# A change to a kernel

A Trainium2 kernel in Tile. Each change is traced through the code before it is run; then its result is given, and at the end why.

## The inputs

From the reference program:

~~~python
D_MODEL = 1024
BATCH = 1
SEQ = 1024
DEPTH = 2
CHUNK = 64
RW_HEAD_DIM = 64
RW_WIDTH = D_MODEL // 2
RW_HEADS = RW_WIDTH // RW_HEAD_DIM
DECAY_LORA = 64
AAA_LORA = 64
AT_HEAD_DIM = 64
AT_WIDTH = D_MODEL // 2
AT_HEADS = AT_WIDTH // AT_HEAD_DIM
LEFT_CHUNKS = 8
BAND_CHUNKS = LEFT_CHUNKS + 1
REL_CLIP = 2 * CHUNK
SG_CHUNK = 128
SG_WIDTH = D_MODEL
SG_GROUPS = 8
SG_GROUP_DIM = SG_WIDTH // SG_GROUPS
SHIFT_WIDTH = 3 * RW_WIDTH + DECAY_LORA + AAA_LORA
EVEN_IN = SHIFT_WIDTH + RW_WIDTH + 4 * AT_WIDTH
EVEN_MIX = RW_WIDTH + AT_WIDTH
ODD_IN = 3 * SG_WIDTH
RMS_EPS = 1e-6
LN_EPS = 1e-5
GN_EPS = 64e-5
NEG_INF = -1e30
kernel_name = "hybrid_rwkv7_chunkattn_gmlp_encoder"
_first_inputs = setup_inputs
_narrow_inputs = setup_inputs
~~~

The reference program's inputs, by name, type and shape:

~~~text
x: float32 [1, 1024, 1024]
norm_g: float32 [2, 1024]
w_in_e: float32 [1, 1024, 4224]
shift_mu: float32 [1, 1664]
rw_w0: float32 [1, 512]
rw_w2: float32 [1, 64, 512]
rw_a0: float32 [1, 512]
rw_a2: float32 [1, 64, 512]
rw_kk: float32 [1, 512]
rw_ka: float32 [1, 512]
rw_rk: float32 [1, 8, 64]
rw_lnx_g: float32 [1, 512]
rw_lnx_b: float32 [1, 512]
att_bias: float32 [1, 8, 257]
w_out_e: float32 [1, 1024, 1024]
w_in_o: float32 [1, 1024, 3072]
sg_ln_g: float32 [1, 1024]
sg_ln_b: float32 [1, 1024]
sg_w: float32 [1, 8, 128, 128]
sg_b: float32 [1, 8, 128]
w_out_o: float32 [1, 1024, 1024]
final_g: float32 [1024]
~~~

## The kernel

This version passes the check below. Parts that the changes do not touch are left out, as marked.

~~~python
from contextlib import ExitStack
import concourse.bass as bass
import concourse.tile as tile
from concourse import bass_utils, mybir
from concourse.masks import make_identity
from concourse._compat import with_exitstack
F32 = mybir.dt.float32
F32R = mybir.dt.float32r
I32 = mybir.dt.int32
BF16 = mybir.dt.bfloat16
AF = mybir.ActivationFunctionType
ALU = mybir.AluOpType
AX = mybir.AxisListType
PSUM = bass.MemoryType.PSUM
DRAM = bass.MemoryType.DRAM
P = 128
T = 1024
D = 1024
KO = 8
NPAIR = 4
C = 64
NPRE = 2
LEAD = 6
PFB = 10
SQB = 2
SLB = 1
SQT = 'bv'
SQTB = 2
VO = 0
YH = 0
YL = 1
XSB = 5
HTB = 3
WP = 0
YP = 1
LATE = 1
NPO = 1
QP = 48
FILLS = [5] * 4 + [3] * 4
QA = 12
QB = [120, 24, 24, 24]
QC = [[8, 8, 8]] * 4
W0SCALE = 0.6065306597126334
def f32(ap):
    return ap.bitcast(F32)
def rsqrt_small(nc, pool, out, v, tag):
    shp = list(v.shape)
    t = pool.tile(shp, F32, tag=tag, name="rsq_t")
    nc.vector.tensor_single_scalar(out.bitcast(I32), v.bitcast(I32), 1, op=ALU.arith_shift_right)
    nc.vector.tensor_scalar(out.bitcast(I32), out.bitcast(I32), -1, 0x5F3759DF, op0=ALU.mult, op1=ALU.add)
    if shp[1] == 1:
        h = pool.tile(shp, F32, tag=tag + "h", name="rsq_h")
        nc.vector.tensor_single_scalar(h, v, -0.5, op=ALU.mult)
    for _ in range(3):
# ... lines 55 to 61 left out
def trunk_kernel(
    ctx, tc, x, norm_g, w_in_e, shift_mu, rw_w0, rw_w2, rw_a0, rw_a2, rw_kk, rw_ka, rw_rk,
    rw_lnx_g, rw_lnx_b, att_bias, w_out_e, w_in_o, sg_ln_g, sg_ln_b, sg_w, sg_b,
    w_out_o, final_g, out, dbg=None,
):
# ... lines 67 to 69 left out
    cp = ctx.enter_context(tc.tile_pool(name="const", bufs=1))
    dr = ctx.enter_context(tc.tile_pool(name="dram", bufs=1, space=DRAM))
    xp = ctx.enter_context(tc.tile_pool(name="xn", bufs=1, side="right"))
    pf_ = ExitStack()
    fl = pf_.enter_context(tc.tile_pool(name="fl", bufs=1, side="right"))
    ident = cp.tile([P, P], F32, name="ident")
    make_identity(nc, ident)
    gmask = cp.tile([P, P], F32, name="gmask")
    nc.vector.memset(gmask, 1.0)
# ... lines 79 to 84 left out
    rows = [
        (norm_g.rearrange("a (r c) -> (a r) c", c=P), 16),
# ... lines 87 to 95 left out
    ]
    nrow = sum(n for _, n in rows)
    pi = ExitStack()
    ca = pi.enter_context(tc.tile_pool(name="ca", bufs=1))
    p0_ = ExitStack()
    p0 = p0_.enter_context(tc.tile_pool(name="p0", bufs=1))
    prow = ca.tile([P, P], F32, name="prow")
    bones = ca.tile([P, P], F32R, name="bones")
    nc.gpsimd.memset(prow, 0.0)
    nc.gpsimd.memset(prow[0:64, 0:64], 1.0)
    nc.gpsimd.memset(prow[64:128, 64:128], 1.0)
    nc.gpsimd.tensor_copy(bones, prow)
    nc.gpsimd.memset(prow, 0.0)
    ones = ca.tile([P, 1], F32, name="ones")
    nc.gpsimd.memset(ones, 1.0)
    smask = ca.tile([P, 8, 64], F32, name="smask")
    nc.gpsimd.memset(smask, 1.0)
    nc.gpsimd.memset(smask[:, :, 0:1], 0.0)
    o = 0
    offs = []
    for ap, n in rows:
        offs.append(o)
        o += n
    def load_params():
        for (ap, n), o in zip(rows, offs):
            nc.sync.dma_start(prow[o:o + n, :], ap)
        w2a2 = p0.tile([P, 512], F32, name="w2a2")
        nc.sync.dma_start(w2a2[0:64, :], rw_w2[0])
        nc.sync.dma_start(w2a2[64:128, :], rw_a2[0])
        lw_ = p0.tile([P, 512], F32R, name="lw_")
        nc.gpsimd.tensor_copy(w2s[0:64], w2a2[0:64])
        nc.gpsimd.tensor_copy(a2s[64:128], w2a2[64:128])
        nc.gpsimd.tensor_tensor(lw_[0:64], w2a2[0:64], f32(w2s[0:64]), op=ALU.subtract)
        nc.gpsimd.tensor_tensor(lw_[64:128], w2a2[64:128], f32(a2s[64:128]), op=ALU.subtract)
        nc.gpsimd.tensor_copy(w2s[64:128], lw_[0:64])
        nc.gpsimd.tensor_copy(a2s[0:64], lw_[64:128])
    par = cp.tile([P, nrow], F32, name="par")
    O_G, O_MU, O_W0, O_A0, O_KK, O_KA, O_RK, O_LG, O_LB, O_SG = offs
    def col(off, j):
        return par[:, off + j:off + j + 1]
    w2s = ca.tile([P, 512], F32R, name="w2s")
    a2s = ca.tile([P, 512], F32R, name="a2s")
    omm = cp.tile([P, 13], F32, name="omm")
    hw0 = cp.tile([P, 4], F32, name="hw0")
    ha0 = cp.tile([P, 4], F32, name="ha0")
    hka = cp.tile([P, 4], F32, name="hka")
    oka = cp.tile([P, 4], F32, name="oka")
    hlg = cp.tile([P, 4], F32, name="hlg")
    hlb = cp.tile([P, 4], F32, name="hlb")
    hsg = cp.tile([P, 8], F32, name="hsg")
    hrk = cp.tile([P, 4], F32, name="hrk")
    def derive():
        nc.vector.tensor_scalar(omm, par[:, O_MU:O_MU + 13], -1.0, 1.0, op0=ALU.mult, op1=ALU.add)
        for dst, off in ((hw0, O_W0), (ha0, O_A0), (hka, O_KA), (hrk, O_RK), (hlg, O_LG), (hlb, O_LB)):
            nc.vector.tensor_single_scalar(dst, par[:, off:off + 4], 0.5, op=ALU.mult)
        nc.vector.tensor_single_scalar(hsg, par[:, O_SG:O_SG + 8], 0.5, op=ALU.mult)
        nc.vector.tensor_scalar(oka, par[:, O_KA:O_KA + 4], -0.5, 1.0, op0=ALU.mult, op1=ALU.add)
    def dtile(name, shape):
        return dr.tile(shape, F32, name=name)
# ... lines 155 to 166 left out
    def load_w(wp, src, c0, n=P, bufs=2, rp=None):
        wh = wp.tile([P, KO, n], F32R, tag="wh", name="wh", bufs=bufs)
        wl = wp.tile([P, KO, n], F32R, tag="wl", name="wl", bufs=bufs)
        src = src[:, c0:c0 + n].rearrange("(k p) c -> p k c", p=P)
        for i in range(2):
            ks = slice(4 * i, 4 * i + 4)
            raw = (rp or wp).tile([P, 4, n], F32, tag="wraw", name="wraw", bufs=2)
            nc.sync.dma_start(raw, src[:, ks])
            nc.scalar.copy(wh[:, ks], raw)
            nc.gpsimd.tensor_tensor(wl[:, ks], raw, f32(wh[:, ks]), op=ALU.subtract)
        return wh, wl
    def run(steps):
        for _ in steps:
            pass
    class Fill:
        def __init__(self):
            self.steps, self.mark, self.fresh = None, None, False
            self.order = mybir.DependencyInfo(mybir.DependencyClass.NoSync, mybir.DependencyReason.SCHED_ONLY)
        def pump(self, n, mark):
            self.mark, self.fresh = mark, True
            for _ in range(n):
                next(self.steps, None)
            self.mark = None
        def __call__(self, inst, start):
            if self.mark is not None and (self.fresh or start):
                tc.add_manual_dep(inst.ins, self.mark.ins.name, self.order, reason="issue order")
                self.fresh = False
    fill = Fill()
    def mm3_steps(ps, ah, al, bh, bl, nk=KO):
        for k in range(nk):
            fill(nc.tensor.matmul(ps, lhsT=ah(k), rhs=bh(k), start=(k == 0), stop=False), k == 0)
            yield
            fill(nc.tensor.matmul(ps, lhsT=ah(k), rhs=bl(k), start=False, stop=False), False)
            yield
            fill(nc.tensor.matmul(ps, lhsT=al(k), rhs=bh(k), start=False, stop=(k == nk - 1)), False)
            if k < nk - 1:
                yield
    def mm3(*args):
        run(mm3_steps(*args))
    xH = xp.tile([P, KO, T], F32R, tag="xH", name="xH")
    xL = xp.tile([P, KO, T], F32R, tag="xL", name="xL")
    pw = ExitStack()
    wp = pw.enter_context(tc.tile_pool(name="wts", bufs=2, side="right"))
    pa = ExitStack()
    ps_acc = pa.enter_context(tc.tile_pool(name="ps_acc", bufs=2, space=PSUM))
    pr = ExitStack()
    ps_m = pr.enter_context(tc.tile_pool(name="ps_m", bufs=2, space=PSUM))
    ps_zy = pr.enter_context(tc.tile_pool(name="ps_zy", bufs=1, space=PSUM))
    ps_u = pr.enter_context(tc.tile_pool(name="ps_u", bufs=1, space=PSUM))
    ps_s = pr.enter_context(tc.tile_pool(name="ps_s", bufs=1, space=PSUM))
    ps_x = pr.enter_context(tc.tile_pool(name="ps_x", bufs=1, space=PSUM))
    def rms_scale(pool, xt, xs):
        ssq = pool.tile([P, 1], F32, tag="ssq", name="ssq", bufs=3)
        rstd = pool.tile([P, 1], F32, tag="rstd", name="rstd", bufs=3)
        sq = xs if xs is not xt else pool.tile([P, D], BF16, tag="junk", name="junk", bufs=2)
        nc.scalar.activation(sq, xt, AF.Square, accum_out=ssq)
        nc.vector.tensor_scalar(ssq, ssq, 1.0 / D, 1e-6, op0=ALU.mult, op1=ALU.add)
        rsqrt_small(nc, pool, rstd, ssq, "rsq0")
        nc.vector.tensor_scalar_mul(xs, xt, rstd)
    def norm_t(psp, tag, xss, goff, xH, xL, hf):
        sl = slice(hf * 512, hf * 512 + 512)
        for c in range(KO):
            pst = psp.tile([P, 4, P], F32, tag=tag, name="pst")
            for i in range(4):
                nc.tensor.transpose(pst[:, i], xss[i][:, c * P:(c + 1) * P], ident)
            pf = pst.rearrange("p a b -> p (a b)")
            nc.scalar.activation(xH[:, c, sl], pf, AF.Copy, scale=col(goff, c))
            nc.vector.scalar_tensor_tensor(
                xL[:, c, sl], pf, col(goff, c), f32(xH[:, c, sl]), op0=ALU.mult, op1=ALU.subtract)
    xt0 = [p0.tile([P, D], F32, tag="xt", name="xt", bufs=8) for _ in range(8)]
    for t in range(4):
        nc.sync.dma_start(xt0[t], x[t * P:(t + 1) * P, :])
    load_params()
    w_lora = load_w(wp, w_in_e[0], 1536)
    for t in range(4, 8):
        nc.sync.dma_start(xt0[t], x[t * P:(t + 1) * P, :])
    psp = ps_zy.tile([P, P], F32, tag="zy", name="psp")
    nc.tensor.transpose(psp, prow, ident)
    nc.vector.tensor_copy(par, psp[:, 0:nrow])
    derive()
    for hf in range(2):
        for xt in xt0[4 * hf:4 * hf + 4]:
            rms_scale(p0, xt, xt)
        norm_t(ps_m, "m", xt0[4 * hf:4 * hf + 4], O_G, xH, xL, hf)
    p0_.close()
    def proj_cm(*args, **kw):
        run(proj_steps(*args, **kw))
    def proj_steps(src, c0, evac, w=None, step=512):
        wh, wl = w or load_w(wp, src, c0)
        for hf in range(2):
            ps = ps_acc.tile([P, 512], F32, tag="acc", name="acc")
            for o in range(0, 512, step):
                sl = slice(hf * 512 + o, hf * 512 + o + step)
                yield from mm3_steps(ps[:, o:o + step], lambda k: wh[:, k, :], lambda k: wl[:, k, :],
                                     lambda k: xH[:, k, sl], lambda k: xL[:, k, sl])
                if o + step < 512:
                    yield
            evac(ps, hf)
            yield
    pcs = cp.tile([P, 16, 4], F32, name="pcs")
    ra = pi.enter_context(tc.tile_pool(name="ra", bufs=2, reuse_waits="tile"))
    def shifted(dsts, j):
        prev = [None]
        def evac(ps, hf):
            tm = ra.tile([P, 513], F32, tag="tm", name="tm", bufs=2)
            nc.scalar.activation(tm[:, 1:513], ps, AF.Copy, scale=col(O_MU, j))
            if hf == 0:
                nc.gpsimd.memset(tm[:, 0:1], 0.0)
            else:
                nc.gpsimd.tensor_copy(tm[:, 0:1], prev[0][:, 512:513])
            prev[0] = tm
            nc.vector.scalar_tensor_tensor(
                dsts[hf], ps, omm[:, j:j + 1], tm[:, 0:512], op0=ALU.mult, op1=ALU.add)
        return evac
    def gate_evac(dst):
        def evac(ps, hf):
            gt = fl.tile([P, 2, 512], F32, tag="gt", name="gt", bufs=2)
            nc.scalar.activation(gt[:, 0], ps, AF.Tanh, scale=0.5)
            nc.vector.scalar_tensor_tensor(gt[:, 1], gt[:, 0], 1.0, ps, op0=ALU.add, op1=ALU.mult)
            nc.sync.dma_start(dst[:, hf * 512:hf * 512 + 512], gt[:, 1])
        return evac
    xw = ra.tile([P, T], F32R, tag="xw", name="xw", bufs=1)
    xa = ra.tile([P, T], F32R, tag="xa", name="xa", bufs=1)
    xl = ra.tile([P, T], F32R, tag="xl", name="xl", bufs=1)
    wad = [ra.tile([P, 512], F32, tag="lw", name="wad", bufs=2) for _ in range(2)]
    sh_wad = shifted(wad, 12)
    def lora_evac(ps, hf):
        sh_wad(ps, hf)
        sl = slice(hf * 512, hf * 512 + 512)
        w, a = wad[hf][0:64], wad[hf][64:128]
        nc.scalar.activation(w, w, AF.Tanh)
        nc.scalar.copy(xw[0:64, sl], w)
        nc.scalar.copy(xa[64:128, sl], a)
        nc.gpsimd.tensor_tensor(xl[0:64, sl], w, f32(xw[0:64, sl]), op=ALU.subtract)
        nc.gpsimd.tensor_tensor(xl[64:128, sl], a, f32(xa[64:128, sl]), op=ALU.subtract)
        nc.gpsimd.tensor_copy(xw[64:128, sl], w)
        nc.gpsimd.tensor_copy(xa[0:64, sl], a)
    proj_cm(w_in_e[0], 1536, lora_evac, w_lora)
    BIG = 1e30
    sk = dr.tile([8, P, 512], F32, name="sk")
    bQ_d = [dr.tile([P, 256], F32, name=f"bQ_d{h}") for h in range(8)]
    bTap = lambda h: bass.AP(sk.tensor, sk.offset + 128 + h * P * 512, [[511, P], [1, 256]])
    def att_tables():
        ab = ra.tile([8, 257], F32, tag="tb", name="ab", bufs=3)
        nc.sync.dma_start(ab, att_bias[0])
        ext = ra.tile([8, 384], F32, tag="tb", name="ext", bufs=3)
        nc.vector.memset(ext, 0.0)
        nc.vector.tensor_scalar(ext[:, 0:257], ab, ab[:, 256:257], -1.0, op0=ALU.subtract, op1=ALU.mult)
        nc.sync.dma_start(sk[:, :, 0:384], ext.unsqueeze(1).to_broadcast([8, P, 384]))
        for h in range(8):
            bt_ = ra.tile([P, 256], F32, tag="tb", name="bt_", bufs=3)
            nc.sync.dma_start(bt_, bTap(h))
            nc.vector.memset(bt_[64:128, 0:64], BIG)
            pt = ps_u.tile([P, 256], F32, tag="uy", name="pt")
            nc.tensor.transpose(pt[:, 128:256], bt_[:, 0:128], ident)
            nc.tensor.transpose(pt[:, 0:128], bt_[:, 128:256], ident)
            bq_ = ra.tile([P, 256], F32, tag="tb", name="bq_", bufs=3)
            nc.scalar.copy(bq_, pt)
            nc.sync.dma_start(bQ_d[h], bq_)
    wT_d = dr.tile([P, 2, 8, P], F32, name="wT_d")
    Rb_d = dr.tile([P, 8, P], F32, name="Rb_d")
    def spatial_tables():
        for g in range(0, 8, 2):
            tb = lambda shape, dt=F32: ra.tile(shape, dt, tag="tb", name="tb", bufs=3)
            sw = tb([P, 2, P])
            nc.sync.dma_start(sw, sg_w[0, g:g + 2].rearrange("g i j -> i g j"))
            pt = ps_u.tile([P, 2, P], F32, tag="uy", name="pt")
            for i in range(2):
                nc.tensor.transpose(pt[:, i], sw[:, i], ident)
            wT = tb([P, 2, P])
            nc.scalar.copy(wT, pt)
# ... lines 338 to 341 left out
            wTl = tb([P, 2, P])
            nc.gpsimd.tensor_tensor(wTl, wT, f32(wTh), op=ALU.subtract)
            nc.sync.dma_start(wT_d[:, 1, g:g + 2], wTl)
            psr = ps_u.tile([1, 2, P], F32, tag="uy", name="psr")
# ... lines 346 to 352 left out
            psR = ps_u.tile([P, 2, P], F32, tag="uy", name="psR")
# ... lines 354 to 357 left out
            nc.sync.dma_start(Rb_d[:, g:g + 2], Rb)
    c3 = lambda t_: t_.rearrange("p (a b) -> p a b", b=64)
    for p in range(NPAIR):
        rT = [ra.tile([P, 512], F32, tag="rT", name="rT", bufs=4) for _ in range(2)]
        kT = [ra.tile([P, 512], F32, tag="kT", name="kT", bufs=4) for _ in range(2)]
        vT = [ra.tile([P, 512], F32, tag="vT", name="vT", bufs=4) for _ in range(2)]
        proj_cm(w_in_e[0], 512 + p * P, shifted(kT, 4 + p))
        proj_cm(w_in_e[0], p * P, shifted(rT, p))
        proj_cm(w_in_e[0], 1024 + p * P, shifted(vT, 8 + p))
        rs = ra.tile([P, T], F32, tag="rs", name="rs", bufs=1)
        for hf in range(2):
            sq = ra.tile([P, 512], F32, tag=SQT, name="sq", bufs=SQTB)
            nc.scalar.activation(sq, kT[hf], AF.Square, scale=col(O_KK, p))
            psn = ps_m.tile([P, 512], F32, tag="m", name="psn")
            sqh = ra.tile([P, 512], F32R, tag="sqh", name="sqh", bufs=SQB)
            nc.scalar.activation(sqh, kT[hf], AF.Square, scale=col(O_KK, p))
            sql = ra.tile([P, 512], F32R, tag="sql", name="sql", bufs=SLB)
            nc.vector.tensor_tensor(sql, sq, f32(sqh), op=ALU.subtract)
            nc.tensor.matmul(psn, lhsT=bones, rhs=sqh, start=True, stop=False)
            nc.tensor.matmul(psn, lhsT=bones, rhs=sql, start=False, stop=True)
            nc.vector.tensor_single_scalar(rs[:, hf * 512:hf * 512 + 512], psn, 1e-24, op=ALU.max)
        nc.scalar.activation(rs, rs, AF.Ln)
        nc.scalar.activation(rs, rs, AF.Exp, scale=-0.5)
        for hf in range(2):
            tsl = slice(hf * 512, hf * 512 + 512)
            psl = slice(p * P, p * P + P)
            r, k, v = rT[hf], kT[hf], vT[hf]
            psw = ps_m.tile([P, 512], F32, tag="m", name="psw")
            nc.tensor.matmul(psw, lhsT=w2s[:, psl], rhs=xw[:, tsl], start=True, stop=False)
            nc.tensor.matmul(psw, lhsT=w2s[0:64, psl], rhs=xl[0:64, tsl], start=False, stop=True)
            lw = ra.tile([P, 512], F32, tag="lw", name="lw", bufs=2)
            nc.scalar.activation(lw, psw, AF.Tanh, scale=0.5, bias=hw0[:, p:p + 1])
            nc.vector.tensor_scalar(lw, lw, -0.5 * W0SCALE, -0.5 * W0SCALE, op0=ALU.mult, op1=ALU.add)
            cs = ra.tile([P, 512], F32, tag="cs", name="cs", bufs=2)
            nc.vector.tensor_tensor_scan(
                cs, smask.rearrange("p a b -> p (a b)"), lw, 0.0, op0=ALU.mult, op1=ALU.add)
            e1 = ra.tile([P, 8, 65], F32, tag="e1", name="e1", bufs=2)
            nc.gpsimd.memset(e1[:, :, 0:1], 1.0)
            nc.scalar.activation(e1[:, :, 1:65], c3(cs), AF.Exp)
            em = ra.tile([P, 512], F32, tag="em", name="em", bufs=2)
            nc.scalar.activation(em, cs, AF.Exp, scale=-1.0)
            nc.gpsimd.tensor_copy(pcs[:, 8 * hf:8 * hf + 8, p], e1[:, :, 64])
            psa = ps_m.tile([P, 512], F32, tag="m", name="psa")
            nc.tensor.matmul(psa, lhsT=a2s[:, psl], rhs=xa[:, tsl], start=True, stop=False)
            nc.tensor.matmul(psa, lhsT=a2s[64:128, psl], rhs=xl[64:128, tsl], start=False, stop=True)
            ta = ra.tile([P, 512], F32, tag="ta", name="ta", bufs=2)
            nc.scalar.activation(ta, psa, AF.Tanh, scale=0.5, bias=ha0[:, p:p + 1])
            km = ra.tile([P, 512], F32, tag="km", name="km", bufs=2)
            nc.vector.tensor_scalar(km, ta, hka[:, p:p + 1], oka[:, p:p + 1], op0=ALU.mult, op1=ALU.add)
            nc.vector.tensor_scalar(ta, ta, 0.5, 0.5, op0=ALU.mult, op1=ALU.add)
            nc.gpsimd.tensor_tensor(km, km, k, op=ALU.mult)
            kn = ra.tile([P, 512], F32, tag="kn", name="kn", bufs=2)
            nc.vector.scalar_tensor_tensor(kn, k, col(O_KK, p), rs[:, tsl], op0=ALU.mult, op1=ALU.mult)
            ar = ra.tile([P, 8, P], F32, tag="ar", name="ar", bufs=2)
            bk = ra.tile([P, 8, P], F32, tag="bk", name="bk", bufs=2)
# ... lines 413 to 421 left out
            kmh = ra.tile([P, 512], F32R, tag="sqh", name="kmh", bufs=SQB)
            nc.scalar.copy(kmh, km)
            kml = ra.tile([P, 512], F32R, tag="sql", name="kml", bufs=SLB)
            nc.gpsimd.tensor_tensor(kml, km, f32(kmh), op=ALU.subtract)
            psb = ps_m.tile([P, 512], F32, tag="m", name="psb")
            nc.tensor.matmul(psb, lhsT=bones, rhs=kmh, start=True, stop=False)
            mark = nc.tensor.matmul(psb, lhsT=bones, rhs=kml, start=False, stop=True)
            b_ = ra.tile([P, 512], F32, tag="bv", name="bv", bufs=2)
# ... lines 430 to 432 left out
            psv = ps_m.tile([P, 512], F32, tag="m", name="psv")
            for i in range(4):
                nc.tensor.transpose(psv[:, i * P:(i + 1) * P], v[:, i * P:(i + 1) * P], ident)
            vt = ra.tile([P, 4, P], F32, tag="vt", name="vt", bufs=2)
            nc.scalar.copy(vt.rearrange("p a b -> p (a b)"), psv)
# ... lines 438 to 445 left out
    re_ = pe.enter_context(tc.tile_pool(name="re", bufs=1, reuse_waits="tile"))
    rb = p2.enter_context(tc.tile_pool(name="rb", bufs=1, side="right", reuse_waits="tile"))
    quart = [dict() for _ in range(4)]
    Sst = [rb.tile([P, 4, P], F32, name=f"S{i}") for i in range(2)]
    for i in range(2):
        nc.gpsimd.memset(Sst[i], 0.0)
    def stage_a(q):
# ... lines 453 to 456 left out
        def rest(cg, bk, g, bt, uv):
            c0 = 4 * q + 2 * cg
            for i in range(2):
                nc.gpsimd.tensor_tensor(
                    bk[:, :, i, :], bk[:, :, i, :], pcs[:, c0 + i, :].unsqueeze(2).to_broadcast([P, 4, P]), op=ALU.mult)
            for pj in range(2):
                pst = ps_m.tile([P, 4, P], F32, tag="m", name="pst")
                for j in range(2):
                    for i in range(2):
                        nc.tensor.transpose(pst[:, 2 * j + i], bk[:, 2 * pj + j, i, :], ident)
                nc.scalar.copy(bt[:, 2 * pj:2 * pj + 2].rearrange("p j i t -> p (j i) t"), pst)
                psk = ps_m.tile([64, 2, 2, P], F32, tag="m", name="psk")
                for i in range(2):
                    for j in range(2):
                        for h in range(2):
                            hs = slice(64 * h, 64 * h + 64)
                            nc.tensor.matmul(psk[:, i, j, hs], lhsT=g[64:128, 2 * pj + j, i, h, 0:64],
                                             rhs=uv[64:128, i, 2 * pj + j, hs], start=True, stop=True)
                nc.scalar.copy(uv[0:64, :, 2 * pj:2 * pj + 2, :], psk)
        for cg in range(2):
            o = 4 * q + 2 * cg
            uv = rq.tile([P, 2, 4, P], F32, tag="uv", name="uv", bufs=2)
            ar = rq.tile([P, 4, 2, P], F32, tag="ar", name="ar", bufs=2)
            bk = (rb if q == 0 and cg else re_).tile(
# ... lines 481 to 486 left out
            g = rq.tile([P, 4, 2, 2, P], F32, tag="G", name="G", bufs=2)
            bt = rq.tile([P, 4, 2, P], F32, tag="bt", name="bt", bufs=2)
            for pj in range(2):
                psg = [ps_m.tile([P, 4, P], F32, tag="m", name=f"psg{h}") for h in range(2)]
# ... lines 491 to 509 left out
    def stage_b(q):
        d = quart[q]
        nd = dr.tile([2, 32, 32, 32], F32, tag="nd", name="nd", bufs=2)
        nd2 = dr.tile([2, 32, 32, 32], F32, tag="nd2", name="nd2", bufs=2)
# ... lines 514 to 518 left out
        nb = re_.tile([P, 32, 32], F32, tag="nb", name="nb", bufs=1)
# ... lines 520 to 522 left out
        nq = re_.tile([P, 16, 32], F32, tag="nq", name="nq", bufs=1)
# ... lines 524 to 526 left out
        tmp = re_.tile([P, 128], F32, tag="nbt", name="nbt", bufs=1)
# ... lines 528 to 543 left out
        nt = re_.tile([96, 2, 16, 32], F32, tag="nt", name="nt", bufs=1)
        xs = re_.tile([96, 512], F32, tag="nq", name="xs", bufs=1)
# ... lines 546 to 548 left out
        psx = ps_x.tile([96, 512], F32, tag="x", name="psx")
# ... lines 550 to 555 left out
        psx2 = ps_x.tile([96, 512], F32, tag="x", name="psx2")
# ... lines 557 to 564 left out
    def stage_c(q):
        d = quart[q]
        yt = [rb.tile([P, 512], F32, tag="yt", name="yt", bufs=2) for _ in range(2)]
        d["yt"] = yt
        ph = [(p, h, slice(64 * h, 64 * h + 64)) for p in range(NPAIR) for h in range(2)]
        for c in range(4):
# ... lines 571 to 575 left out
            zy = ps_zy.tile([P, 4, P], F32, tag="zy", name="zy")
# ... lines 577 to 580 left out
            z = rb.tile([64, 4, P], F32, tag="z", name="z", bufs=1)
# ... lines 582 to 584 left out
            uy = ps_u.tile([P, 4, P], F32, tag="uy", name="uy")
# ... lines 586 to 590 left out
            ss = ps_s.tile([P, 4, 64], F32, tag="ss", name="ss")
# ... lines 592 to 603 left out
    def stage_d(q):
        for a in range(2):
            yt = quart[q]["yt"][a]
            y3 = yt.rearrange("p (h n) -> p h n", n=64)
            st = rb.tile([P, 8], F32, tag="st", name="st", bufs=2)
            nc.vector.reduce_sum(st, y3, axis=AX.X)
            nc.vector.tensor_single_scalar(st, st, 1.0 / 64, op=ALU.mult)
            cen = rb.tile([P, 8, 64], F32, tag="cen", name="cen", bufs=2)
            nc.gpsimd.tensor_tensor(cen, y3, st.unsqueeze(2).to_broadcast([P, 8, 64]), op=ALU.subtract)
            sq = rb.tile([P, 8, 64], F32, tag="cen", name="sq", bufs=2)
            nc.scalar.activation(sq, cen, AF.Square)
            vr = rb.tile([P, 8], F32, tag="vr", name="vr", bufs=2)
            nc.vector.reduce_sum(vr, sq, axis=AX.X)
            nc.vector.tensor_scalar(vr, vr, 1.0 / 64, 64e-5, op0=ALU.mult, op1=ALU.add)
            rg = rb.tile([P, 8], F32, tag="rg", name="rg", bufs=2)
# ... lines 619 to 623 left out
            psy = ps_x.tile([P, 4, P], F32, tag="x", name="psy")
            for p in range(NPAIR):
                nc.tensor.transpose(psy[:, p], c4[:, p], ident)
            bg = rb.tile([P, 4, 2, P], F32, tag="bg", name="bg", bufs=1)
# ... lines 628 to 634 left out
    def split_evac(dst, scale, o):
        def evac(ps, hf):
            hl = fl.tile([P, 2, 512], F32R, tag="gt", name="hl", bufs=2)
            nc.scalar.activation(hl[:, o], ps, AF.Copy, scale=scale)
            nc.vector.scalar_tensor_tensor(hl[:, 1 - o], ps, scale, f32(hl[:, o]), op0=ALU.mult, op1=ALU.subtract)
            nc.sync.dma_start(dst[:, :, hf * 512:hf * 512 + 512].rearrange("x p t -> p x t"), f32(hl))
        return evac
    def vb_evac(p):
        def evac(ps, hf):
            vs = fl.tile([P, 512], F32, tag="gt", name="vs", bufs=2)
            nc.scalar.activation(vs, ps, AF.Copy, scale=0.5)
            pv = ps_acc.tile([P, 4, 2, 64], F32, tag="acc", name="pv")
            for i in range(4):
                nc.tensor.transpose(pv[:, i].rearrange("p h d -> p (h d)"), vs[:, i * P:(i + 1) * P], ident)
            vv = fl.tile([P, 4, 2, 2, 64], F32R, tag="gt", name="vv", bufs=2)
            nc.scalar.copy(vv[:, :, :, 0], pv)
            nc.vector.tensor_tensor(vv[:, :, :, 1], pv, f32(vv[:, :, :, 0]), op=ALU.subtract)
            nc.sync.dma_start(
                vb_d[p][hf * 512:hf * 512 + 512].rearrange("(a t) h x d -> t a (h x d)", t=P),
                f32(vv).rearrange("p a h x d -> p a (h x d)"))
        return evac
    def att_steps(p, step=512):
        for c0, evac, in ((2176, split_evac(q_d[p], -0.125, 1)),
                          (2688, split_evac(k_d[p], 1.0, 0)),
                          (3200, vb_evac(p)), (3712, gate_evac(gb_d[p]))):
            yield from proj_steps(w_in_e[0], c0 + p * P, evac, step=step)
    ready = set()
    def early_steps():
        for p in range(NPAIR):
            yield from att_steps(p)
            ready.add(p)
# ... lines 666 to 681 left out
    al = pb.enter_context(tc.tile_pool(name="al", bufs=1, reuse_waits="tile"))
    heads = [dict() for _ in range(8)]
    def att_load(h):
        d = heads[h]
        p, hs = h // 2, slice(64 * (h % 2), 64 * (h % 2) + 64)
        bQ = al.tile([P, 256], F32, tag="bQ", name="bQ", bufs=2)
        T1q = al.tile([64, T], F32R, tag="T1q", name="T1q", bufs=2)
        T2q = al.tile([P, T], F32R, tag="T2q", name="T2q", bufs=2)
        T1k = al.tile([64, T], F32R, tag="T1k", name="T1k", bufs=2)
        T2k = al.tile([P, T], F32R, tag="T2k", name="T2k", bufs=2)
# ... lines 692 to 696 left out
        mr = al.tile([P, 2, 8], F32, tag="mr", name="mr", bufs=2)
        sm = al.tile([P, 2, 8], F32, tag="sm", name="sm", bufs=2)
        fm = al.tile([P, 8], F32, tag="fm", name="fm", bufs=2)
        vb = al.tile([P, 8, P], F32R, tag="vb", name="vb", bufs=2)
# ... lines 701 to 712 left out
    at = pb.enter_context(tc.tile_pool(name="at", bufs=1, reuse_waits="tile"))
    pq = ExitStack()
    ps_t = pq.enter_context(tc.tile_pool(name="ps_t", bufs=6 - NPO, space=PSUM, reuse_waits="tile"))
    ps_po = pq.enter_context(tc.tile_pool(name="ps_po", bufs=NPO, space=PSUM, reuse_waits="tile"))
    late = []
    def sums_row(d, mr, sm, half_):
        sl = slice(4 * half_, 4 * half_ + 4)
        nc.vector.tensor_tensor(sm[:, 0, sl], sm[:, 0, sl], sm[:, 1, sl], op=ALU.add)
        nc.vector.reciprocal(mr[:, 1, sl], sm[:, 0, sl])
        pt = ps_t.tile([4, P], F32, tag="s", name="ptm")
        nc.tensor.transpose(pt, mr[:, 1, sl], ident)
        rr = at.tile([4, P], F32, tag="rr", name="rr", bufs=2)
        nc.vector.tensor_copy(rr, pt)
        rd = dr.tile([4 * P], F32, tag="rd", name="rd", bufs=6)
        nc.sync.dma_start(rd.rearrange("(j c) -> j c", c=P), rr)
        d["rd"].append(rd)
    def att_a(h):
# ... lines 730 to 737 left out
        def scores(dst, qs, ks):
            nc.tensor.matmul(dst, lhsT=T1q[:, qs], rhs=T1k[:, ks], start=True, stop=False)
            nc.tensor.matmul(dst, lhsT=T2q[:, qs], rhs=T2k[:, ks], start=False, stop=True)
        for j in range(8):
# ... lines 742 to 744 left out
            pf = at.tile([P, 640], F32, tag="pf", name="pf", bufs=PFB)
# ... lines 746 to 748 left out
            if one:
                sc = ps_t.tile([P, 512], F32, tag="s", name="sc")
                sf, sn = sc[:, 0:nf], sc[:, nf:nf + nw]
                scores(sc[:, 0:nf + nw], qs, slice(f0 * P, (j + 1) * P))
            if nf:
                if not one:
                    sf = ps_t.tile([P, 384], F32, tag="s", name="sf")
# ... lines 756 to 759 left out
            if not one:
                sn = ps_t.tile([P, 256], F32, tag="s", name="sn")
# ... lines 762 to 777 left out
    def att_b(h):
# ... lines 779 to 781 left out
        if hh == 0:
            d["yb"] = [at.tile([P, 512], F32, tag="yb", name="yb", bufs=3) for _ in range(2)]
        for half_ in range(2):
# ... lines 785 to 787 left out
            po = ps_po.tile([P, 512], F32, tag="po", name="po")
            groups = [[0], [1, 3], [2]] if half_ == 0 else [[4], [3], [2, 0], [1, 6], [5, 7]]
            for n, grp in enumerate(groups):
                st = ps_t.tile([P, 512], F32, tag="s", name="st")
                ph = at.tile([P, 512], F32R, tag="ph", name="ph", bufs=3)
                pl = at.tile([P, 512], F32R, tag="pl", name="pl", bufs=3)
                o, outs = 0, []
                for kb in grp:
                    lo, hi = max(kb, q0), min(kb + 4, q0 + 3)
                    outs.append((kb, slice(o, o + (hi + 1 - lo) * P), slice((lo - q0) * P, (hi + 1 - q0) * P)))
                    for j in range(lo, hi + 1):
                        k0 = (kb - max(0, j - 4)) * P
                        nc.tensor.transpose(st[:, o:o + P], pfs[j][:, k0:k0 + P], ident)
                        o += P
                nc.scalar.copy(ph[:, 0:o], st[:, 0:o])
                nc.vector.tensor_tensor(pl[:, 0:o], st[:, 0:o], f32(ph[:, 0:o]), op=ALU.subtract)
                for i, (kb, is_, os_) in enumerate(outs):
                    nc.tensor.matmul(po[:, os_], lhsT=vb[:, kb], rhs=ph[:, is_], start=(n == 0), stop=False)
# ... lines 806 to 808 left out
                if h == 7 and late and half_ == 1:
                    sums_row(*late.pop())
                yield last
            lo_ = at.tile([64, 512], F32, tag="lo", name="lo", bufs=1)
            nc.scalar.copy(lo_, po[64:128, :])
            nc.vector.tensor_tensor(yb[64 * hh:64 * hh + 64, :], po[0:64, :], lo_, op=ALU.add)
            if hh == 1:
                gb = at.tile([P, 512], F32, tag="gb", name="gb", bufs=2)
                nc.sync.dma_start(gb, gb_d[p][:, tok])
                rc = at.tile([P, 512], F32, tag="rc", name="rc", bufs=2)
# ... lines 819 to 827 left out
    def place_wout(*pools):
        return ([t_[:, k] for t_ in pools[0::2] for k in range(t_.shape[1])],
                [t_[:, k] for t_ in pools[1::2] for k in range(t_.shape[1])])
    def load_wout(pool, src, k, hi=nc.scalar.copy, lo=None):
        raw = pool.tile([P, D], F32, tag="wraw", name="wraw", bufs=2)
        nc.sync.dma_start(raw, src[k * P:(k + 1) * P, :])
        hi(WH[k], raw)
        (lo or (nc.vector if k % 2 else nc.gpsimd)).tensor_tensor(WL[k], raw, f32(WH[k]), op=ALU.subtract)
    def out_steps(t, ps_o, src, k0, parts, resid, ht, hp, hi=nc.scalar.copy, lo=nc.vector):
        tok = slice(t * P, t * P + P)
        yh, yl = [], []
        k1 = 0
        for i, nk in enumerate(parts):
            raw = op.tile([P, nk, P], F32, tag=f"yraw{i}", name="yraw", bufs=2)
            nc.sync.dma_start(raw, src[k1:k1 + nk, :, tok].rearrange("k p c -> p k c"))
            h_ = op.tile([P, nk, P], F32R, tag=f"yh{i}", name="yh", bufs=2)
            l_ = op.tile([P, nk, P], F32R, tag=f"yl{i}", name="yl", bufs=2)
            hi(h_, raw)
            lo.tensor_tensor(l_, raw, f32(h_), op=ALU.subtract)
            yh += [h_[:, k] for k in range(nk)]
            yl += [l_[:, k] for k in range(nk)]
            k1 += nk
        for n in range(2):
            ns = slice(512 * n, 512 * n + 512)
            xt = hp.tile([P, 512], F32, tag="res", name="res", bufs=2)
            nc.sync.dma_start(xt, resid(t)[:, ns])
            ps = ps_o.tile([P, 512], F32, tag="acc", name="acc")
            yield from mm3_steps(ps, lambda k: yh[k], lambda k: yl[k],
                                 lambda k: WH[k0 + k][:, ns], lambda k: WL[k0 + k][:, ns], k1)
            ht[n] = xt if ht[n] is None else ht[n]
            nc.vector.tensor_tensor(ht[n], ps, xt, op=ALU.add)
            yield
    def out_proj(*args):
        run(out_steps(*args))
    po_ = ExitStack()
    def fill_steps():
        nonlocal WH, WL, op
        yield from early
        pw.close()
        pf_.close()
        WH, WL = place_wout(xp.tile([P, KO, D], F32R, tag="xH", name="WH"),
                            xp.tile([P, KO, D], F32R, tag="xL", name="WL"))
        op = po_.enter_context(tc.tile_pool(name="op", bufs=1, side="right"))
# ... lines 871 to 874 left out
        for t in range(8):
            ht = [None, None]
            yield from out_steps(t, ps_acc, ya_d, 0, [4], lambda t: x[t * P:(t + 1) * P, :], ht, op, *yeng)
            for n in range(2):
                nc.sync.dma_start(hp_d[t][:, 512 * n:512 * n + 512], ht[n])
            if t < 4:
                load_wout(op, w_out_e[0], 4 + t, *weng)
    WH = WL = op = None
    fill.steps = fill_steps()
    a_steps = (None for h in range(8) for _ in att_a(h))
    for _ in range(LEAD):
        next(a_steps)
        fill.pump(QA, mark0)
    for h in range(8):
        for inst in att_b(h):
            fill.pump(FILLS[h], inst)
            next(a_steps, None)
    run(fill.steps)
    po_.close()
    pq.close()
# ... lines 895 to 898 left out
    xp2 = pc_.enter_context(tc.tile_pool(name="xn2", bufs=1, reuse_waits="tile"))
    xH2 = xp2.tile([P, KO, T], F32R, name="xH2")
    xL2 = xp2.tile([P, KO, T], F32R, name="xL2")
    lp = ctx.enter_context(tc.tile_pool(name="lp", bufs=1, side="right", reuse_waits="tile"))
    wpv = ExitStack()
    wvs = [wpv.enter_context(tc.tile_pool(name="wv0", bufs=2, side="right", reuse_waits="tile"))]
    wv = [load_w(wvs[0], w_in_o[0], 1024, n=256, bufs=1)]
    pl_ = ExitStack()
    ps_v = pl_.enter_context(tc.tile_pool(name="ps_v", bufs=4, space=PSUM, side="right", reuse_waits="tile"))
    with tc.tile_pool(name="oh", bufs=1, reuse_waits="tile") as oh, \
            tc.tile_pool(name="oy", bufs=1, reuse_waits="tile") as op, \
            tc.tile_pool(name="ps_ot", bufs=2, space=PSUM, reuse_waits="tile") as ps_ot:
        xss = []
        for t in range(8):
            ht = oh.tile([P, D], F32, tag="ht", name="ht", bufs=HTB)
            out_proj(t, ps_acc, yb_d, 4, [4], lambda t: hp_d[t], [ht[:, 0:512], ht[:, 512:1024]], op,
                     nc.gpsimd.tensor_copy if YH else nc.scalar.copy, nc.gpsimd if YL else nc.vector)
            nc.sync.dma_start(h_d[t], ht)
            xss.append(oh.tile([P, D], F32, tag="xs", name="xs", bufs=XSB))
            rms_scale(oh, ht, xss[t])
            if t % 4 == 3:
                norm_t(ps_ot, "m", xss[t - 3:], O_G + 8, xH2, xL2, t // 4)
    pa.close()
    y2_d = dr.tile([KO, P, T], F32, name="y2_d")
    v8t = xp.tile([P, 8, D], F32, tag="xH", name="v8t")
    misc = xp.tile([P, 6, 8, P], F32R, tag="xL", name="misc")
    nc.sync.dma_start(f32(misc[:, 4:6]), wT_d)
    wvs.append(wpv.enter_context(tc.tile_pool(name="wv1", bufs=2, side="right", reuse_waits="tile")))
    v8 = [v8t[:, t, :] for t in range(8)]
    sv = lp.tile([P, 4, 8], F32, name="sv")
    for c2 in range(2):
        ws = [wv.pop() if wv else load_w(wvs[i], w_in_o[0], 1024 + 256 * (2 * c2 + i), n=256, bufs=1, rp=wvs[0])
              for i in range(2)]
        for i, t4 in ([(0, 0), (0, 1), (1, 0), (1, 1)] if VO else [(0, 0), (1, 0), (0, 1), (1, 1)]):
            if True:
                cb = 2 * c2 + i
                wh, wl = ws[i]
                for t in range(4 * t4, 4 * t4 + 4):
                    ts_ = slice(t * P, t * P + P)
                    ps = ps_v.tile([P, 256], F32, tag="acc", name="accv")
                    mm3(ps, lambda k: xH2[:, k, ts_], lambda k: xL2[:, k, ts_],
                        lambda k: wh[:, k, :], lambda k: wl[:, k, :])
                    nc.scalar.activation(v8[t][:, 256 * cb:256 * cb + 256], ps, AF.Gelu_apprx_tanh,
                                         accum_out=sv[:, cb, t:t + 1])
    wpv.close()
    lq = ctx.enter_context(tc.tile_pool(name="lq", bufs=1, side="right", reuse_waits="tile"))
    Rb = lq.tile([P, 8, P], F32, name="Rb")
    nc.sync.dma_start(Rb, Rb_d)
    wo = ctx.enter_context(tc.tile_pool(name="wo", bufs=1, side="right", reuse_waits="tile"))
    pu_ = ExitStack()
    wp = pu_.enter_context(tc.tile_pool(name="wts4", bufs=2, reuse_waits="tile"))
    ps_m = pl_.enter_context(tc.tile_pool(name="ps_m1", bufs=2, space=PSUM, reuse_waits="tile"))
    Wpre = [wo.tile([P, NPRE, D], F32R, name=n) for n in ("WHp", "WLp")]
    mu = lp.tile([P, 8], F32, name="mu")
# ... lines 953 to 956 left out
    va = lp.tile([P, 8], F32, name="va")
    for t in range(8):
        junk = lq.tile([P, D], mybir.dt.bfloat16, tag="junk", name="junk", bufs=1)
        nc.scalar.activation(junk, v8[t], AF.Square, bias=mu[:, t:t + 1], accum_out=va[:, t:t + 1])
    nc.vector.tensor_scalar(va, va, 1.0 / D, 1e-5, op0=ALU.mult, op1=ALU.add)
    vr = lp.tile([P, 8], F32, name="vr")
# ... lines 963 to 965 left out
    for g in range(8):
        wu = load_w(wp, w_in_o[0], 128 * g)
        wg = load_w(wp, w_in_o[0], 2048 + 128 * g)
        vh, vl = misc[:, 2 * (g % 2)], misc[:, 2 * (g % 2) + 1]
        vg = v8t[:, :, g * P:(g + 1) * P]
        nc.scalar.copy(vh, vg)
        nc.gpsimd.tensor_tensor(vl, vg, f32(vh), op=ALU.subtract)
        for hf in range(2):
            sl = slice(hf * 512, hf * 512 + 512)
            pu = ps_v.tile([P, 512], F32, tag="acc", name="accu")
            mm3(pu, lambda k: wu[0][:, k], lambda k: wu[1][:, k],
                lambda k: xH2[:, k, sl], lambda k: xL2[:, k, sl])
            y = lq.tile([P, 512], F32, tag="y", name="y", bufs=2)
            nc.scalar.activation(y, pu, AF.Gelu_apprx_tanh)
            pg = ps_v.tile([P, 512], F32, tag="acc", name="accg")
            mm3(pg, lambda k: wg[0][:, k], lambda k: wg[1][:, k],
                lambda k: xH2[:, k, sl], lambda k: xL2[:, k, sl])
            th = lq.tile([P, 512], F32, tag="th", name="th", bufs=2)
            nc.scalar.activation(th, pg, AF.Tanh, scale=0.5)
            nc.vector.scalar_tensor_tensor(th, th, 1.0, pg, op0=ALU.add, op1=ALU.mult)
            nc.gpsimd.tensor_tensor(y, y, th, op=ALU.mult)
            psv = ps_m.tile([P, 4, 2, P], F32, tag="m", name="psv")
# ... lines 988 to 991 left out
            s_ = lq.tile([P, 4, P], F32, tag="s_", name="s_", bufs=2)
# ... lines 993 to 996 left out
            nc.vector.tensor_tensor(y, y, s_.rearrange("p a b -> p (a b)"), op=ALU.mult)
            nc.sync.dma_start(y2_d[g][:, sl], y)
        if g == 4:
            WH, WL = place_wout(*Wpre)
# ... lines 1001 to 1005 left out
    WH, WL = place_wout(*Wpre, xp.tile([P, KO, D], F32R, tag="xH", name="WH")[:, 0:KO - NPRE],
                        xp.tile([P, KO, D], F32R, tag="xL", name="WL")[:, 0:KO - NPRE])
    with tc.tile_pool(name="op1", bufs=1, reuse_waits="tile") as op, \
            tc.tile_pool(name="ps_o1", bufs=6, space=PSUM, reuse_waits="tile") as ps_o:
        fg = op.tile([P, D], F32, name="fg")
# ... lines 1011 to 1013 left out
        for t in range(8):
            ht = op.tile([P, D], F32, tag="ht", name="ht", bufs=4)
            out_proj(t, ps_o, y2_d, 0, [6, 2], lambda t: h_d[t], [ht[:, 0:512], ht[:, 512:1024]], op)
            ssq = op.tile([P, 1], F32, tag="ssq", name="ssq", bufs=2)
            junk = op.tile([P, D], BF16, tag="junk", name="junk", bufs=2)
            nc.scalar.activation(junk, ht, AF.Square, accum_out=ssq)
            nc.vector.tensor_scalar(ssq, ssq, 1.0 / D, 1e-6, op0=ALU.mult, op1=ALU.add)
            rstd = op.tile([P, 1], F32, tag="rstd", name="rstd", bufs=2)
# ... lines 1022 to 1024 left out
_INS = ['x', 'norm_g', 'w_in_e', 'shift_mu', 'rw_w0', 'rw_w2', 'rw_a0', 'rw_a2', 'rw_kk', 'rw_ka', 'rw_rk',
        'rw_lnx_g', 'rw_lnx_b', 'att_bias', 'w_out_e', 'w_in_o', 'sg_ln_g', 'sg_ln_b', 'sg_w', 'sg_b', 'w_out_o', 'final_g']
_OUTS = [((1, 1024, 1024), 'float32')]
def kernel(**inputs):
    import numpy as _np
    import concourse.bacc as _bacc
    import concourse.tile as _tile
    from concourse import mybir as _mybir
    from concourse.bass_utils import run_bass_kernel_spmd as _run
    nc = _bacc.Bacc("TRN2", target_bir_lowering=False, num_devices=1)
    arrays, args = {}, []
    for name in _INS:
# ... lines 1037 to 1040 left out
        args.append(nc.dram_tensor(f"in_{name}_dram", a.shape, _mybir.dt.from_np(a.dtype), kind="ExternalInput").ap())
    for i, (shape, dtype) in enumerate(_OUTS):
        dt = _mybir.dt.from_np(_np.dtype(dtype))
        args.append(nc.dram_tensor(f"out_{i}_dram", shape, dt, kind="ExternalOutput").ap())
# ... lines 1045 to 1050 left out
~~~

## The check

Each version is built for the chip and then run in the instruction-level simulator with its race detector on. The run must end, and the outputs must be finite and agree with the reference within bounds. A version can fail by a data race, a semaphore race, a deadlock, NaN or inf, wrong values, a read of memory that it has not written, or a refusal by the build. The simulator fills memory that was never written with NaN and refuses most reads of bytes that still belong to an earlier tile. Tile gives a tile its slot at its first write; tiles of one tag take their slots in the order in which the code first writes them, while other ready work may be reordered; a deadlock over slots is found when the kernel is built.

## Change 1, to the kernel above

~~~diff
--- before.py
+++ after.py
@@ -22,6 +22,7 @@
 NPRE = 2
 LEAD = 6
 PFB = 10
+TMB = 2
 SQB = 2
 SLB = 1
 SQT = 'bv'
@@ -83,7 +84,6 @@
                 out=blk, in_=blk, compare_op=ALU.is_ge, fill=0.0,
                 base=-1 if q == 0 else 0, pattern=[[1, 64]], channel_multiplier=-1)
     rows = [
-        (norm_g.rearrange("a (r c) -> (a r) c", c=P), 16),
         (shift_mu.rearrange("a (r c) -> (a r) c", c=P), 13),
         (rw_w0.rearrange("a (r c) -> (a r) c", c=P), 4),
         (rw_a0.rearrange("a (r c) -> (a r) c", c=P), 4),
@@ -130,7 +130,8 @@
         nc.gpsimd.tensor_copy(w2s[64:128], lw_[0:64])
         nc.gpsimd.tensor_copy(a2s[0:64], lw_[64:128])
     par = cp.tile([P, nrow], F32, name="par")
-    O_G, O_MU, O_W0, O_A0, O_KK, O_KA, O_RK, O_LG, O_LB, O_SG = offs
+    O_MU, O_W0, O_A0, O_KK, O_KA, O_RK, O_LG, O_LB, O_SG = offs
+    gcol = cp.tile([P, 16], F32, name="gcol")
     def col(off, j):
         return par[:, off + j:off + j + 1]
     w2s = ca.tile([P, 512], F32R, name="w2s")
@@ -230,45 +231,55 @@
             for i in range(4):
                 nc.tensor.transpose(pst[:, i], xss[i][:, c * P:(c + 1) * P], ident)
             pf = pst.rearrange("p a b -> p (a b)")
-            nc.scalar.activation(xH[:, c, sl], pf, AF.Copy, scale=col(goff, c))
+            nc.scalar.activation(xH[:, c, sl], pf, AF.Copy, scale=gcol[:, goff + c:goff + c + 1])
             nc.vector.scalar_tensor_tensor(
-                xL[:, c, sl], pf, col(goff, c), f32(xH[:, c, sl]), op0=ALU.mult, op1=ALU.subtract)
+                xL[:, c, sl], pf, gcol[:, goff + c:goff + c + 1], f32(xH[:, c, sl]), op0=ALU.mult, op1=ALU.subtract)
     xt0 = [p0.tile([P, D], F32, tag="xt", name="xt", bufs=8) for _ in range(8)]
+    grow = p0.tile([16, P], F32, name="grow")
+    nc.sync.dma_start(grow, norm_g.rearrange("a (r c) -> (a r) c", c=P))
     for t in range(4):
         nc.sync.dma_start(xt0[t], x[t * P:(t + 1) * P, :])
-    load_params()
     w_lora = load_w(wp, w_in_e[0], 1536)
     for t in range(4, 8):
         nc.sync.dma_start(xt0[t], x[t * P:(t + 1) * P, :])
-    psp = ps_zy.tile([P, P], F32, tag="zy", name="psp")
-    nc.tensor.transpose(psp, prow, ident)
-    nc.vector.tensor_copy(par, psp[:, 0:nrow])
-    derive()
+    w_k0 = load_w(wp, w_in_e[0], 512)
+    load_params()
+    psg_ = ps_zy.tile([P, 16], F32, tag="zy", name="psg_")
+    nc.tensor.transpose(psg_, grow, ident[0:16, 0:16])
+    nc.vector.tensor_copy(gcol, psg_)
     for hf in range(2):
         for xt in xt0[4 * hf:4 * hf + 4]:
             rms_scale(p0, xt, xt)
-        norm_t(ps_m, "m", xt0[4 * hf:4 * hf + 4], O_G, xH, xL, hf)
+        norm_t(ps_m, "m", xt0[4 * hf:4 * hf + 4], 0, xH, xL, hf)
+        if hf == 0:
+            psp = ps_zy.tile([P, P], F32, tag="zy", name="psp")
+            nc.tensor.transpose(psp, prow, ident)
+            nc.vector.tensor_copy(par, psp[:, 0:nrow])
+            derive()
     p0_.close()
     def proj_cm(*args, **kw):
         run(proj_steps(*args, **kw))
     def proj_steps(src, c0, evac, w=None, step=512):
-        wh, wl = w or load_w(wp, src, c0)
+        w = w or load_w(wp, src, c0)
         for hf in range(2):
-            ps = ps_acc.tile([P, 512], F32, tag="acc", name="acc")
-            for o in range(0, 512, step):
-                sl = slice(hf * 512 + o, hf * 512 + o + step)
-                yield from mm3_steps(ps[:, o:o + step], lambda k: wh[:, k, :], lambda k: wl[:, k, :],
-                                     lambda k: xH[:, k, sl], lambda k: xL[:, k, sl])
-                if o + step < 512:
-                    yield
-            evac(ps, hf)
-            yield
+            yield from half_steps(w, hf, evac, step)
+    def half_steps(w, hf, evac, step=512):
+        wh, wl = w
+        ps = ps_acc.tile([P, 512], F32, tag="acc", name="acc")
+        for o in range(0, 512, step):
+            sl = slice(hf * 512 + o, hf * 512 + o + step)
+            yield from mm3_steps(ps[:, o:o + step], lambda k: wh[:, k, :], lambda k: wl[:, k, :],
+                                 lambda k: xH[:, k, sl], lambda k: xL[:, k, sl])
+            if o + step < 512:
+                yield
+        evac(ps, hf)
+        yield
     pcs = cp.tile([P, 16, 4], F32, name="pcs")
     ra = pi.enter_context(tc.tile_pool(name="ra", bufs=2, reuse_waits="tile"))
     def shifted(dsts, j):
         prev = [None]
         def evac(ps, hf):
-            tm = ra.tile([P, 513], F32, tag="tm", name="tm", bufs=2)
+            tm = ra.tile([P, 513], F32, tag="tm", name="tm", bufs=TMB)
             nc.scalar.activation(tm[:, 1:513], ps, AF.Copy, scale=col(O_MU, j))
             if hf == 0:
                 nc.gpsimd.memset(tm[:, 0:1], 0.0)
@@ -301,7 +312,12 @@
         nc.gpsimd.tensor_tensor(xl[64:128, sl], a, f32(xa[64:128, sl]), op=ALU.subtract)
         nc.gpsimd.tensor_copy(xw[64:128, sl], w)
         nc.gpsimd.tensor_copy(xa[0:64, sl], a)
-    proj_cm(w_in_e[0], 1536, lora_evac, w_lora)
+    new_half = lambda tag: ra.tile([P, 512], F32, tag=tag, name=tag, bufs=4)
+    kT = [new_half("kT") for _ in range(2)]
+    sh_k = shifted(kT, 4)
+    for hf in range(2):
+        run(half_steps(w_lora, hf, lora_evac))
+        run(half_steps(w_k0, hf, sh_k))
     BIG = 1e30
     sk = dr.tile([8, P, 512], F32, name="sk")
     bQ_d = [dr.tile([P, 256], F32, name=f"bQ_d{h}") for h in range(8)]
@@ -358,10 +374,10 @@
             nc.sync.dma_start(Rb_d[:, g:g + 2], Rb)
     c3 = lambda t_: t_.rearrange("p (a b) -> p a b", b=64)
     for p in range(NPAIR):
-        rT = [ra.tile([P, 512], F32, tag="rT", name="rT", bufs=4) for _ in range(2)]
-        kT = [ra.tile([P, 512], F32, tag="kT", name="kT", bufs=4) for _ in range(2)]
-        vT = [ra.tile([P, 512], F32, tag="vT", name="vT", bufs=4) for _ in range(2)]
-        proj_cm(w_in_e[0], 512 + p * P, shifted(kT, 4 + p))
+        rT, vT = ([new_half(tag) for _ in range(2)] for tag in ("rT", "vT"))
+        if p > 0:
+            kT = [new_half("kT") for _ in range(2)]
+            proj_cm(w_in_e[0], 512 + p * P, shifted(kT, 4 + p))
         proj_cm(w_in_e[0], p * P, shifted(rT, p))
         proj_cm(w_in_e[0], 1024 + p * P, shifted(vT, 8 + p))
         rs = ra.tile([P, T], F32, tag="rs", name="rs", bufs=1)
@@ -917,7 +933,7 @@
             xss.append(oh.tile([P, D], F32, tag="xs", name="xs", bufs=XSB))
             rms_scale(oh, ht, xss[t])
             if t % 4 == 3:
-                norm_t(ps_ot, "m", xss[t - 3:], O_G + 8, xH2, xL2, t // 4)
+                norm_t(ps_ot, "m", xss[t - 3:], 8, xH2, xL2, t // 4)
     pa.close()
     y2_d = dr.tile([KO, P, T], F32, name="y2_d")
     v8t = xp.tile([P, 8, D], F32, tag="xH", name="v8t")
~~~

### Trace

1. The hunks, in order.
- H1 adds `TMB = 2`.
- H2 drops `norm_g` from `rows`; `nrow` shrinks by 16 and every offset falls by 16.
- H3 unpacks nine offsets and adds `gcol` [128,16] in `cp`.
- H4 reads the scale from `gcol`; adds `grow` [16,128] in `p0`; adds `w_k0 = load_w(wp, w_in_e[0], 512)` (tags `wh`, `wl`, `wraw`); moves `load_params()` later; adds `psg_` on tag `zy`; moves `psp`, `par` and `derive()` to after `norm_t` of hf 0; splits `half_steps` out of `proj_steps`; sets `tm` bufs to `TMB`.
- H5 interleaves the lora and k0 halves; `kT` for p=0 is created early.
- H6 skips the k projection at p=0.
- H7 passes `goff` 8.

2. Offsets. The old list had ten names for ten rows; now nine for nine. Every use of `O_G` in the printed code (both `norm_t` calls) is replaced. The left-out parts cannot be checked for another use. `gcol[:, r]` is row r of `norm_g` viewed as 16 rows of 128: columns 0..7 are layer 0, 8..15 layer 1, as `O_G + c` and `O_G + 8 + c` were with `O_G = 0`. The values agree.

3. The new transpose. `grow` has 16 partitions, `ident[0:16, 0:16]` has 16, both start at partition 0, and `psg_` is [128,16] fp32, 64 bytes in one bank. The DMA fills all of `grow` before the read, and `tensor_copy(gcol, psg_)` runs on VectorE, which may read PSUM. `gcol` lives in `cp`, so it survives to the layer-1 `norm_t`.

4. Tag `zy`, one slot. `psg_` is written first and freed by the copy to `gcol`. That copy depends on nothing later, so `psp` gets the slot. Who reads `par` first? `rms_scale` and `norm_t` no longer touch it; the first reader is `derive()`, then `shifted`, both after `tensor_copy(par, ...)`. `prow` rows beyond `nrow` hold the zeros of the memset. This place is sound.

5. Weight tags `wh`/`wl`, `bufs=2`. `w_lora` takes slot 0 and `w_k0` slot 1. The next load is r of p=0, which needs `w_lora` released after its hf 1 matmuls. Those matmuls need `xH`, `xL` and an `acc` slot, none of which needs the r weights. `wraw` (2 slots) is freed by the ScalarE copy and GpSimd subtract of each half. No cycle arises from the weights themselves.

6. `half_steps` keeps the old body. The lambdas close over `sl` and are consumed by `yield from` inside the same trip. The number of yields per half is unchanged, so `fill.pump` counts hold.

7. Tag `tm`, two slots, under the new interleave. Each `shifted` closure keeps its own `prev`. The lines are:
- write: `nc.scalar.activation(tm[:, 1:513], ps, AF.Copy, scale=col(O_MU, j))`
- at hf 1: `nc.gpsimd.tensor_copy(tm[:, 0:1], prev[0][:, 512:513])`
- read: `scalar_tensor_tensor(dsts[hf], ps, omm[...], tm[:, 0:512], ...)`

In the old order a projection ran hf 0 then hf 1, so at most two `tm` tiles were live: the previous and the current.

8. The loop `for hf in range(2)` by hand, in first-write order:
- lora hf 0: tile A, slot 0. Readers: its own VectorE op, and later the copy of column 512 in lora hf 1.
- k0 hf 0: tile B, slot 1. Readers: its own VectorE op, and later the copy in k0 hf 1.
- lora hf 1: tile C needs a slot at its first write, the activation.
- k0 hf 1: tile D needs a slot, first written after C.

9. Can C get a slot? Slot 0 is free only when A's last reader is done. That reader is `tensor_copy(C[:, 0:1], A[:, 512:513])`, which writes C and so needs C to hold a slot. Slot 1 is free only when B's last reader is done. That reader is `tensor_copy(D[:, 0:1], B[:, 512:513])`, which writes D, and D needs a slot too.

10. Does reordering help? Tiles of one tag are first written in code order: A, B, C, D. So B takes its slot before C, and lora hf 1 cannot slip ahead of k0 hf 0. Even if D went before C, D has no free slot either, since A waits on C and B waits on D. Three tiles must be live together (A, B, C) and `TMB = 2` gives two. `reuse_waits="tile"` on `ra` is unchanged and adds no slot. The cycle A waits on C, C waits on a slot, the slots are held by A and B, holds on every schedule. It is a deadlock over slots, which is found at build.

11. Tag `lw`, `wad` with two slots. `wad[0]` and `wad[1]` are written by lora hf 0 and hf 1 and freed by the `xw`, `xa`, `xl` ops; the later `lw` tiles come after. The interleave adds no tile to this tag.

12. Tag `kT`, four slots. Two tiles are written early for p=0 and read in the p=0 trip; at p=1 two more fill the four; p=2 reuses the p=0 slots after `km` and `kn` read them; p=3 reuses those of p=1. `shifted(kT, 4)` and column 512 match the old `4 + p` and `512 + p * P` at p=0. The generator for `rT, vT` yields two lists of two, with shape and bufs as before.

13. Tag `acc`, two banks. Order: lora0, k0, lora1, k1. Lora0 and k0 are freed by their evacuations; lora1 and k1 then hold both banks while their evacuations wait on `tm`, which extends the block of step 10 to all later projections.

14. Space. `gcol` adds 64 bytes per partition, `par` loses 64, `grow` adds 512 in `p0`. The growth is small, and `wp` keeps its bufs, so no sum is formed.

15. Weighing. Steps 2 to 6, 11 and 12 close. The only fault found is the slot cycle on `tm` in steps 8 to 10, certain on every schedule and met while the kernel is built, before any simulated read, race or value. The forecast is a deadlock: the `tm` tile of lora hf 1 should never receive a slot, because both slots are held by hf 0 tiles whose last readers write the hf 1 tiles.

Verdict before the run: it deadlocks (chance of passing: 3 in 100).

### Result

The version deadlocked.

~~~text
DeadlockException: Deadlock detected!
Tile e1_1232 (needed by I-1233, InstMemset from kernel.py::411) is waiting for a slot of tag 'e1' (without tag= or offset=, a tile's tag is its name) of pool 'ra' (bufs=2); all of that tag's slots are held by e1_813, e1_867.
Tile tm_591 (needed by I-593, InstTensorCopy from kernel.py::287) is waiting for a slot of tag 'tm' (without tag= or offset=, a tile's tag is its name) of pool 'ra' (bufs=2); all of that tag's slots are held by tm_526, tm_562.
Tile acc_656 (needed by I-657, InstMatmult from kernel.py::198) is waiting for a slot of tag 'acc' (without tag= or offset=, a tile's tag is its name) of pool 'ps_acc' (bufs=2); all of that tag's slots are held by acc_566, acc_602.
Tile wraw_1067 (needed by I-1068, InstDMACopy from kernel.py::175) is waiting for a slot of tag 'wraw' (without tag= or offset=, a tile's tag is its name) of pool 'wts' (bufs=2); all of that tag's slots are held by wraw_1003, wraw_999.
Tile wh_997 (needed by I-1001, InstTensorCopy from kernel.py::176) is waiting for a slot of tag 'wh' (without tag= or offset=, a tile's tag is its name) of pool 'wts' (bufs=2); all of that tag's slots are held by wh_646, wh_714.
If the tiles on a line above must be live at the same time, raise bufs= for their tag or give some of them another tag.
  line 1061, in kernel: with _tile.TileContext(nc, schedule_with_timeline_sim=True) as tc:
~~~

## Trying a fix

Steps 8 to 10 found it: `tm_526` and `tm_562` are A and B, `tm_591` is C, and I-593 is the column copy into C. The `acc`, `wh`, `wraw` and `e1` lines are work queued behind it. A repair must free A and B before hf 1.

~~~diff
--- before.py
+++ after.py
@@ -284,7 +284,8 @@
             if hf == 0:
                 nc.gpsimd.memset(tm[:, 0:1], 0.0)
+                prev[0] = ra.tile([P, 1], F32, tag="tmc", name="tmc", bufs=2)
+                nc.gpsimd.tensor_copy(prev[0], tm[:, 512:513])
             else:
-                nc.gpsimd.tensor_copy(tm[:, 0:1], prev[0][:, 512:513])
-            prev[0] = tm
+                nc.gpsimd.tensor_copy(tm[:, 0:1], prev[0])
             nc.vector.scalar_tensor_tensor(
                 dsts[hf], ps, omm[:, j:j + 1], tm[:, 0:512], op0=ALU.mult, op1=ALU.add)
~~~

Column 512 moves to a `tmc` tile at hf 0, so A and B lose their readers in hf 1. Two `tmc` slots serve the lora and k0 closures; later projections run one at a time. The fp32 values are unchanged. The cost is likely 64 bytes per partition, where a third `tm` slot costs about 2 KiB and the printed pools already sum close to 208 KiB. Space, or a fault hidden behind the deadlock, is the remaining risk. Chance of passing: 87 in 100.

The patched version passed the check.

The run confirms that carrying column 512 in `tmc` removes the deadlock and that the space fits in the simulator's build; the patched version was not run on a chip. It cures the fault, keeps the interleave and gives up no part of the change. "A repair must free A and B before hf 1" is too strong: a third `tm` slot would also break the cycle, though whether it fits was not tried. That the `e1` wait is queued behind it rests partly on left-out lines.

## Why change 1 failed

Tile frees a slot only after its tile's last access, and the check states that tiles of one tag are first written in code order. The lines of `shifted` also stand in the original kernel, where `proj_cm` ran hf 0 and hf 1 of one projection back to back, so only two `tm` tiles had to be live.

On a chip. The build stops while the instructions are being ordered, so no program exists and nothing reaches a chip.

The trace in hindsight. Steps 8 to 10 decided it, and they hold. The message names a tensor copy as the instruction needing the slot, where step 8 placed the wait at the activation; both write that tile. Step 2 left open other uses of `O_G` in left-out lines, and step 12 rested on them for other readers of the `kT` tiles; the patched version keeps those changes and settles both for the simulator. No second fault showed.

To carry over. When a change interleaves two loops that carry a pool tile from one trip to the next, as `prev[0]` does, list the tiles of that tag in write order and count how many must be live when the carried tile's last reader writes a new tile of the same tag; that count must not exceed `bufs`.
